# Start-up of layer 0: streaming x and the first forget-gate weights chunk by chunk, with the four first projections accumulated during the load

A Trainium2 kernel in Tile, reviewed for correctness before it was run.

## The reference

~~~python
import math
import jax, jax.numpy as jnp
from jax import lax
import numpy as np
D_MODEL = 1024
BATCH = 1
SEQ = 512
DEPTH = 2
DA_HEADS = 4
DA_QK_DIM = 64
DA_V_DIM = 2 * DA_QK_DIM
DA_QK_WIDTH = DA_HEADS * 2 * DA_QK_DIM
DA_WIDTH = DA_HEADS * DA_V_DIM
ROPE_THETA = 500000.0
ROT_DIM = DA_QK_DIM // 4
Q_BLOCK = 128
HG_HEADS = 4
HG_K_DIM = 128
HG_V_DIM = 128
HG_K_WIDTH = HG_HEADS * HG_K_DIM
HG_V_WIDTH = HG_HEADS * HG_V_DIM
HG_CHUNK = 64
FFN_HIDDEN = -(-8 * D_MODEL // (3 * 256)) * 256
NORM_EPS = 1e-6
IN_SIZES = (DA_QK_WIDTH, DA_QK_WIDTH, DA_WIDTH,
            HG_K_WIDTH, HG_K_WIDTH, HG_K_WIDTH, HG_V_WIDTH, HG_V_WIDTH,
            D_MODEL, D_MODEL)
IN_WIDTH = sum(IN_SIZES)
kernel_name = "hybrid_diffattn_hgrn2_gated_encoder"
def rmsnorm(x, gain):
    xf = x.astype(jnp.float32)
    y = xf * lax.rsqrt(jnp.mean(xf * xf, axis=-1, keepdims=True) + NORM_EPS)
    return (y * gain.astype(jnp.float32)).astype(x.dtype)
def split_columns(p):
    outs, start = [], 0
    for size in IN_SIZES:
        outs.append(p[..., start:start + size])
        start += size
    return outs
def rope_tables(positions):
    inv_freq = ROPE_THETA ** (-(jnp.arange(0, ROT_DIM, 2, dtype=jnp.float32) / ROT_DIM))
    ang = positions.astype(jnp.float32)[..., None] * inv_freq
    return jnp.cos(ang), jnp.sin(ang)
def apply_partial_rope(t, cos, sin):
    c = cos[:, :, None, None, :].astype(t.dtype)
    s = sin[:, :, None, None, :].astype(t.dtype)
    half = ROT_DIM // 2
    t1 = t[..., :half]
    t2 = t[..., half:ROT_DIM]
    rot = jnp.concatenate([t1 * c - t2 * s, t2 * c + t1 * s], axis=-1)
    return jnp.concatenate([rot, t[..., ROT_DIM:]], axis=-1)
def diff_attention(h_q, h_k, h_v, cos, sin, lam, norm_gain, layer):
    B, S, _ = h_q.shape
    q = h_q.reshape(B, S, DA_HEADS, 2, DA_QK_DIM)
    k = h_k.reshape(B, S, DA_HEADS, 2, DA_QK_DIM)
    v = h_v.reshape(B, S, DA_HEADS, DA_V_DIM)
    q = apply_partial_rope(q, cos, sin) * (DA_QK_DIM ** -0.5)
    k = apply_partial_rope(k, cos, sin)
    lam_init = 0.8 - 0.6 * math.exp(-0.3 * layer)
    l32 = lam.astype(jnp.float32)
    lam_full = (jnp.exp(jnp.sum(l32[0] * l32[1])) - jnp.exp(jnp.sum(l32[2] * l32[3]))
                + lam_init)
    nq = S // Q_BLOCK
    qb = q.reshape(B, nq, Q_BLOCK, DA_HEADS, 2, DA_QK_DIM).transpose(1, 0, 2, 3, 4, 5)
    def block(qi):
        s = jnp.einsum('bqhcd,bkhcd->bhcqk', qi, k).astype(jnp.float32)
        p = jax.nn.softmax(s, axis=-1)
        w = p[:, :, 0] - lam_full * p[:, :, 1]
        return jnp.einsum('bhqk,bkhv->bqhv', w.astype(v.dtype), v)
    o = lax.map(block, qb)
    o = o.transpose(1, 0, 2, 3, 4).reshape(B, S, DA_HEADS, DA_V_DIM)
    o = rmsnorm(o, norm_gain.reshape(DA_HEADS, DA_V_DIM)) * (1.0 - lam_init)
    return o.reshape(B, S, DA_WIDTH)
def hgrn_lower_bounds(lb_logits):
    p = jax.nn.softmax(lb_logits.astype(jnp.float32), axis=1)
    c = jnp.cumsum(p, axis=1)
    return c - c[:, :1]
def log_forget(z, lb):
    return jnp.logaddexp(jnp.log(lb), jnp.log1p(-lb) + jax.nn.log_sigmoid(z))
def chunk_scan(q, k, g, v):
    B, S, H, dk = q.shape
    dv = v.shape[-1]
    n = S // HG_CHUNK
    def to_chunks(t):
        return t.reshape(B, n, HG_CHUNK, H, t.shape[-1]).transpose(1, 0, 3, 2, 4)
    tril = jnp.tril(jnp.ones((HG_CHUNK, HG_CHUNK), dtype=bool))
    def step(state, inp):
        qc, kc, gc, vc = inp
        b = jnp.cumsum(gc, axis=2)
        inter = jnp.einsum('bhck,bhkv->bhcv', qc * jnp.exp(b), state)
        diff = b[:, :, :, None, :] - b[:, :, None, :, :]
        decay = jnp.exp(jnp.where(tril[:, :, None], diff, -jnp.inf))
        scores = jnp.einsum('bhtk,bhsk,bhtsk->bhts', qc, kc, decay)
        intra = jnp.einsum('bhts,bhsv->bhtv', scores, vc)
        b_last = b[:, :, -1, :]
        state = (jnp.exp(b_last)[..., None] * state
                 + jnp.einsum('bhck,bhcv->bhkv', kc * jnp.exp(b_last[:, :, None, :] - b), vc))
        return state, inter + intra
    s0 = jnp.zeros((B, H, dk, dv), jnp.float32)
    _, out = lax.scan(step, s0, (to_chunks(q), to_chunks(k), to_chunks(g), to_chunks(v)))
    return out.transpose(1, 0, 3, 2, 4).reshape(B, S, H, dv)
def hgrn2_bidirectional(h_q, h_ff, h_fb, h_i, h_g, lb_f, lb_b, norm_gain):
    B, S, _ = h_q.shape
    f32 = jnp.float32
    q = h_q.astype(f32).reshape(B, S, HG_HEADS, HG_K_DIM)
    v = h_i.astype(f32).reshape(B, S, HG_HEADS, HG_V_DIM)
    g_f = log_forget(h_ff.astype(f32).reshape(B, S, HG_HEADS, HG_K_DIM),
                     lb_f.reshape(HG_HEADS, HG_K_DIM))
    g_b = log_forget(h_fb.astype(f32).reshape(B, S, HG_HEADS, HG_K_DIM),
                     lb_b.reshape(HG_HEADS, HG_K_DIM))
    k_f = -jnp.expm1(g_f)
    k_b = -jnp.expm1(g_b)
    out_f = chunk_scan(q, k_f, g_f, v)
    out_b = chunk_scan(q[:, ::-1], k_b[:, ::-1], g_b[:, ::-1], v[:, ::-1])[:, ::-1]
    o = rmsnorm(out_f + out_b, norm_gain.reshape(HG_HEADS, HG_V_DIM))
    o = o * jax.nn.sigmoid(h_g.astype(f32).reshape(B, S, HG_HEADS, HG_V_DIM))
    return o.reshape(B, S, HG_V_WIDTH).astype(h_q.dtype)
def setup_inputs(seed: int = 0) -> dict:
    key = jax.random.key(seed)
    ks = jax.random.split(key, 18)
    nrm = jax.random.normal
    f32 = jnp.float32
    x = nrm(ks[0], (BATCH, SEQ, D_MODEL), f32)
    offset = jax.random.randint(ks[1], (BATCH, 1), 0, 1024, dtype=jnp.int32)
    positions = offset + jnp.arange(SEQ, dtype=jnp.int32)[None, :]
    w_in = nrm(ks[2], (DEPTH, D_MODEL, IN_WIDTH), f32) * D_MODEL ** -0.5
    da_lambda = nrm(ks[3], (DEPTH, 4, DA_QK_DIM), f32) * 0.1
    da_norm = 1.0 + 0.02 * nrm(ks[4], (DEPTH, DA_WIDTH), f32)
    hg_lb_logits = 0.5 * nrm(ks[5], (2, DEPTH, HG_K_WIDTH), f32)
    hg_norm = 1.0 + 0.02 * nrm(ks[6], (DEPTH, HG_V_WIDTH), f32)
    w_a = nrm(ks[7], (DEPTH, DA_WIDTH, D_MODEL), f32) * DA_WIDTH ** -0.5
    w_b = nrm(ks[8], (DEPTH, HG_V_WIDTH, D_MODEL), f32) * HG_V_WIDTH ** -0.5
    w_o = nrm(ks[9], (DEPTH, D_MODEL, D_MODEL), f32) * D_MODEL ** -0.5
    attn_norm = 1.0 + 0.02 * nrm(ks[10], (DEPTH, D_MODEL), f32)
    ffn_norm = 1.0 + 0.02 * nrm(ks[11], (DEPTH, D_MODEL), f32)
    w_gate = nrm(ks[12], (DEPTH, D_MODEL, FFN_HIDDEN), f32) * D_MODEL ** -0.5
    w_up = nrm(ks[13], (DEPTH, D_MODEL, FFN_HIDDEN), f32) * D_MODEL ** -0.5
    w_down = nrm(ks[14], (DEPTH, FFN_HIDDEN, D_MODEL), f32) * FFN_HIDDEN ** -0.5
    final_norm = 1.0 + 0.02 * nrm(ks[15], (D_MODEL,), f32)
    return {"x": x, "positions": positions, "w_in": w_in, "da_lambda": da_lambda,
            "da_norm": da_norm, "hg_lb_logits": hg_lb_logits, "hg_norm": hg_norm,
            "w_a": w_a, "w_b": w_b, "w_o": w_o, "attn_norm": attn_norm,
            "ffn_norm": ffn_norm, "w_gate": w_gate, "w_up": w_up, "w_down": w_down,
            "final_norm": final_norm}
def reference(x, positions, w_in, da_lambda, da_norm, hg_lb_logits, hg_norm, w_a, w_b,
              w_o, attn_norm, ffn_norm, w_gate, w_up, w_down, final_norm):
    cos, sin = rope_tables(positions)
    lbs = hgrn_lower_bounds(hg_lb_logits)
    for layer in range(DEPTH):
        h = rmsnorm(x, attn_norm[layer])
        proj = h @ w_in[layer]
        (a_q, a_k, a_v, b_q, b_ff, b_fb, b_i, b_g, gate_a, gate_b) = split_columns(proj)
        y_a = diff_attention(a_q, a_k, a_v, cos, sin, da_lambda[layer], da_norm[layer],
                             layer) @ w_a[layer]
        y_b = hgrn2_bidirectional(b_q, b_ff, b_fb, b_i, b_g,
                                  lbs[0, layer].astype(x.dtype).astype(jnp.float32),
                                  lbs[1, layer].astype(x.dtype).astype(jnp.float32),
                                  hg_norm[layer]) @ w_b[layer]
        merged = jax.nn.sigmoid(gate_a) * y_a + jax.nn.sigmoid(gate_b) * y_b
        x = x + merged @ w_o[layer]
        h = rmsnorm(x, ffn_norm[layer])
        x = x + (jax.nn.silu(h @ w_gate[layer]) * (h @ w_up[layer])) @ w_down[layer]
    return rmsnorm(x, final_norm)
_drawn_inputs = setup_inputs
def setup_inputs(seed=0):
    import zlib
    import numpy as np
    out = dict(_drawn_inputs(seed))
    spreads = {}
    factors = {'da_norm': 4.741, 'hg_norm': 6.614, 'ffn_norm': 2.972, 'final_norm': 2.865}
    for name, (base, spread) in spreads.items():
        noise = np.random.default_rng([zlib.crc32(name.encode()), seed]).standard_normal(out[name].shape)
        drawn = base * np.exp(spread * noise) if base else spread * noise
        out[name] = __import__('jax').numpy.asarray(drawn.astype(out[name].dtype))
    for name, factor in factors.items():
        out[name] = (out[name] * factor).astype(out[name].dtype)
    return out
~~~

## The kernel before

This version passed the check below.

Parts that the change does not touch are left out, as marked.

~~~python
import math
from contextlib import ExitStack
import concourse.bass as bass
import concourse.tile as tile
from concourse import mybir
from concourse.masks import make_identity
from concourse._compat import with_exitstack
F32 = mybir.dt.float32
F32R = mybir.dt.float32r
I32 = mybir.dt.int32
I8 = mybir.dt.int8
AF = mybir.ActivationFunctionType
ALU = mybir.AluOpType
AX = mybir.AxisListType
PSUM = bass.MemoryType.PSUM
P = 128
D = 1024
DC = D // P
T = 512
TC = T // P
LAYERS = 2
HEADS = 4
FFN = 2816
FC = FFN // P
EPS = 1e-6
THETA = 500000.0
ROT = 16
FAC = 4
A_Q, A_K, A_V, B_Q, B_FF, B_FB, B_I, B_G, G_A, G_B = (
    0, 512, 1024, 1536, 2048, 2560, 3072, 3584, 4096, 5120)
V_ATT, V_FFN, V_DA, V_HG, V_LB = 0, 16, 32, 40, 48
# ... lines 32 to 35 left out
def kernel_body(
# ... lines 37 to 40 left out
    positions: bass.AP,
    w_in: bass.AP,
    da_lambda: bass.AP,
    w_a: bass.AP,
# ... lines 45 to 51 left out
):
    nc = tc.nc
    PE, DVE, ACT, POOL = nc.tensor, nc.vector, nc.scalar, nc.gpsimd
    load = nc.sync.dma_start
    urgent = tc.high_priority
    def act(o, i, func, bias=None, scale=None, accum=None):
        kw = {}
        if bias is not None:
            kw["bias"] = bias
        if scale is not None:
            kw["scale"] = scale
        if accum is not None:
            kw["accum_out"] = accum
        return ACT.activation(o, i, func, **kw)
    def tt(o, a, b, op):
        return DVE.tensor_tensor(o, a, b, op)
    def stt(o, a, s, b, op0, op1):
        return DVE.scalar_tensor_tensor(o, a, s, b, op0, op1)
    def tsc(o, a, s1, s2, op0, op1=None):
        if op1 is None:
            return DVE.tensor_scalar(o, a, s1, None, op0)
        return DVE.tensor_scalar(o, a, s1, s2, op0, op1)
    def split_act(src, hi, lo):
        return ACT.copy(hi, src), tt(lo, src, hi.bitcast(F32), ALU.subtract)
    def behind(ins, other):
        tc.add_manual_dep(ins.ins, other.ins.name,
                          mybir.DependencyInfo(mybir.DependencyClass.NoSync, mybir.DependencyReason.DATA),
                          reason="keep the tensor engine from waiting")
    cp = ctx.enter_context(tc.tile_pool(name="const", bufs=1))
    wp = ctx.enter_context(tc.tile_pool(name="wraw", bufs=2))
    hp = ctx.enter_context(tc.tile_pool(name="wsplit", bufs=3))
    pm = ctx.enter_context(tc.tile_pool(name="pmain", bufs=4, space=PSUM))
    pside = ctx.enter_context(tc.tile_pool(name="pside", bufs=4, space=PSUM))
    sm = ctx.enter_context(tc.tile_pool(name="small", bufs=2))
    def bank(name="s"):
        return pside.tile([P, T], F32, tag="s", name=name)
    def mbank(name="m"):
        return pm.tile([P, T], F32, tag="m", name=name)
    ident = cp.tile([P, P], F32, name="ident")
    make_identity(nc, ident)
    ones = cp.tile([P, P], F32, name="ones")
    DVE.memset(ones, 1.0)
    ones_r = cp.tile([P, P], F32R, name="ones_r")
    DVE.tensor_copy(ones_r, ones)
    fixed = cp.tile([P, 2], F32, name="fixed")
    eps, one = fixed[:, 0:1], fixed[:, 1:2]
    DVE.memset(eps, EPS)
    DVE.memset(one, 1.0)
    seg = cp.tile([P, 8 * 65], F32, name="seg")
    DVE.memset(seg, 1.0)
    DVE.memset(seg.rearrange("p (b c) -> p b c", c=65)[:, :, 0:1], 0.0)
    masks = cp.tile([P, 5, P], I8, name="masks")
    vecs = cp.tile([P, 64], F32, name="vecs")
    cos = cp.tile([P, TC, 8], F32, name="cos")
    sin = cp.tile([P, TC, 8], F32, name="sin")
    dcoef = cp.tile([P, LAYERS, 2], F32, name="dcoef")
    lbt = cp.tile([P, 8], F32, name="lbt")
    ln1m = cp.tile([P, 8], F32, name="ln1m")
    dgain = cp.tile([P, 8], F32, name="dgain")
    rcol = cp.tile([P, TC], F32, name="rcol")
    rcol8 = cp.tile([P, TC], F32, name="rcol8")
    xT = cp.tile([P, DC, T], F32, name="xT")
    hh = cp.tile([P, DC, T], F32R, tag="hh", name="hh")
    hl = cp.tile([P, DC, T], F32R, tag="hl", name="hl")
    rbc = cp.tile([P, T], F32, name="rbc")
    sacc = cp.tile([P, T], F32, name="sacc")
    ready = {}
    def normed(src, c, gain):
        hi = act(hh[:, c, :], src, AF.Copy, scale=gain)
        return hi, stt(hl[:, c, :], src, gain, hh[:, c, :].bitcast(F32), ALU.mult, ALU.subtract)
    def squares(c, first):
        if first:
            act(sacc, xT[:, c, :], AF.Square)
        else:
            sq = sm.tile([P, T], F32, tag="sq", name="sq")
            act(sq, xT[:, c, :], AF.Square)
            tt(sacc, sacc, sq, ALU.add)
    def absorb(c, gain, first):
        normed(xT[:, c, :], c, gain)
        squares(c, first)
    def rsqrt_mean(o, ps, n):
        act(o, ps, AF.Ln, bias=eps, scale=1.0 / n)
        return act(o, o, AF.Exp, scale=-0.5)
    def row_scale(cols):
        sh = sm.tile([P, T], F32R, tag="sqh", name="sqh", bufs=1)
        sl = sm.tile([P, T], F32R, tag="sql", name="sql", bufs=1)
        _, mark = split_act(sacc, sh, sl)
        ps = bank("ssx")
        behind(PE.matmul(ps, ones_r, sh, start=True, stop=False), mark)
        PE.matmul(ps, ones_r, sl, start=False, stop=True)
        done = rsqrt_mean(rbc, ps, D)
        if cols:
            pt = bank("rt")
            for i in range(TC):
                PE.transpose(pt[:, i * P:(i + 1) * P], rbc[:, i * P:(i + 1) * P], ident)
            DVE.tensor_copy(rcol, pt.rearrange("p (i c) -> p i c", c=P)[:, :, 0])
            tsc(rcol8, rcol, 0.125, None, ALU.mult)
        return done
    def wload(src):
        _, k, c = src.shape
        raw = wp.tile([P, 2048], F32, tag="raw", name="raw")
        v = raw[:, :k * c].rearrange("p (k c) -> p k c", c=c)
        load(v, src)
        return v
    def wsplit(v):
        _, k, c = v.shape
        hi = hp.tile([P, 1024], F32R, tag="hi", name="hi")[:, :k * c].rearrange("p (k c) -> p k c", c=c)
        lo = hp.tile([P, 1024], F32R, tag="lo", name="lo")[:, :k * c].rearrange("p (k c) -> p k c", c=c)
        split_act(v, hi, lo)
        return hi, lo
    def rows(w, k0, nk, c0, n):
        return w[k0 * P:(k0 + nk) * P, c0:c0 + n].rearrange("(k p) c -> p k c", p=P)
    def mm3(ps, lh, ll, rh, rl, start, stop):
        PE.matmul(ps, lh, rh, start=start, stop=False)
        PE.matmul(ps, lh, rl, start=False, stop=False)
        PE.matmul(ps, ll, rh, start=False, stop=stop)
    def project_fm(w, cols, evac, k=DC, ah=None, al=None):
        ah = hh if ah is None else ah
        al = hl if al is None else al
        width = 2048 // k
        i = 0
        while i < len(cols):
            n = 1
            parts = ready.pop(cols[i], None)
            if parts is None:
                while n * P < width and i + n < len(cols) and cols[i + n] == cols[i] + n * P:
                    n += 1
                with urgent():
                    raw = wload(rows(w, 0, k, cols[i], n * P))
            for j in range(n):
                with urgent():
                    wh, wl = parts or wsplit(raw[:, :, j * P:(j + 1) * P])
                ps = mbank()
                for c in range(k):
                    mm3(ps, wh[:, c, :], wl[:, c, :], ah[:, c, :], al[:, c, :], c == 0, c == k - 1)
                with urgent():
                    evac(i + j, ps)
            i += n
    def project_tm(w, c0, evac):
        ps = [mbank() for _ in range(TC)]
        for g in range(2):
            with urgent():
                raw = wload(rows(w, 4 * g, 4, c0, 512))
            for s in range(2):
                with urgent():
                    wh, wl = wsplit(raw[:, 2 * s:2 * s + 2, :])
                for t in range(TC):
                    for j in range(2):
                        c = 4 * g + 2 * s + j
                        tok = slice(t * P, (t + 1) * P)
                        mm3(ps[t], hh[:, c, tok], hl[:, c, tok], wh[:, j, :], wl[:, j, :],
                            c == 0, c == DC - 1)
        for t in range(TC):
            with urgent():
                evac(t, ps[t])
    lnexp = ACT.preload_act_table_set("natural_log_exp_and_others")
    for j in range(5):
        b = 1 << j
        m = masks[:, j, :]
        POOL.memset(m, 1)
        POOL.affine_select(out=m, in_=m, pattern=[[-b, P // b], [0, b]], base=0, channel_multiplier=1,
                           compare_op=ALU.is_ge, fill=0)
        POOL.affine_select(out=m, in_=m, pattern=[[b, P // b], [0, b]], base=b - 1, channel_multiplier=-1,
                           compare_op=ALU.is_ge, fill=0)
    with tc.tile_pool(name="init", bufs=1, reuse_waits="tile") as ip:
        posi = ip.tile([P, TC], I32, name="posi")
        lam = ip.tile([P, 512], F32, name="lam")
        chunks = lambda c, n: load(xT[:, c:c + n, :], x[c * P:(c + n) * P, :].rearrange("(c p) t -> p c t", p=P))
        scale = lambda c, n: norms.extend(normed(xT[:, i, :], i, vecs[:, V_ATT + i:V_ATT + i + 1])
                                          for i in range(c, c + n))
        norms = []
        with urgent():
            ACT.dma_start(vecs, small)
            first = [wp.tile([P, 2048], F32, tag="raw", name="raw")[:, :DC * P].rearrange("p (k c) -> p k c", c=P)
                     for _ in range(2)]
            chunks(0, 1)
            load(first[0][:, 0:4, :], rows(w_in[0], 0, 4, B_FF, P))
            load(first[0][:, 4:8, :], rows(w_in[0], 4, 4, B_FF, P))
            chunks(1, 2)
            chunks(3, 2)
            load(first[1], rows(w_in[0], 0, DC, B_FF + P, P))
            chunks(5, 3)
            load(posi, positions.rearrange("o (c p) -> p (o c)", p=P))
        load(lam, da_lambda.rearrange("l a b -> (l a b)").unsqueeze(0).to_broadcast([P, 512]))
        with urgent():
            for i in range(2):
                ready[B_FF + i * P] = [hp.tile([P, 1024], F32R, tag=tag, name=tag).rearrange("p (k c) -> p k c", c=P)
                                       for tag in ("hi", "lo")]
            def split(i, k0, n):
                hi, lo = ready[B_FF + i * P]
                k = slice(k0, k0 + n)
                norms.append(split_act(first[i][:, k, :], hi[:, k, :], lo[:, k, :]))
            split(0, 0, 4)
            scale(0, 2)
            split(0, 4, 4)
            scale(2, 2)
            split(1, 0, 4)
            scale(4, 2)
            split(1, 4, 4)
            scale(6, 2)
            for a, b in zip(norms, norms[1:]):
                for j in range(2):
                    behind(b[j], a[j])
        with tc.issue_after(norms[-1][1].ins):
            for c in range(DC):
                squares(c, c == 0)
            lv = lam.rearrange("p (g j e) -> p g j e", j=2, e=64)
            lp = ip.tile([P, 4, 64], F32, name="lp")
            tt(lp, lv[:, :, 0, :], lv[:, :, 1, :], ALU.mult)
            ls = ip.tile([P, 4], F32, name="ls")
            DVE.tensor_reduce(ls, lp, AX.X, ALU.add)
            act(ls, ls, AF.Exp)
            for l in range(LAYERS):
                lam_init = 0.8 - 0.6 * math.exp(-0.3 * l)
                DVE.memset(dcoef[:, l, 0:1], 1.0)
                tt(dcoef[:, l, 1:2], ls[:, 2 * l + 1:2 * l + 2], ls[:, 2 * l:2 * l + 1], ALU.subtract)
                tsc(dcoef[:, l, 1:2], dcoef[:, l, 1:2], -lam_init, None, ALU.add)
                tsc(dgain[:, 4 * l:4 * l + 4], vecs[:, V_DA + 4 * l:V_DA + 4 * l + 4],
                    1.0 - lam_init, None, ALU.mult)
            lg = vecs[:, V_LB:V_LB + 16].rearrange("p (d l h) -> p d l h", d=2, l=2)
            sme = ip.tile([P, 2, 2, 4], F32, name="sme")
            smx = ip.tile([P, 2, 4], F32, name="smx")
            tt(smx, lg[:, :, 0, :], lg[:, :, 1, :], ALU.max)
            for l in range(2):
                tt(sme[:, :, l, :], lg[:, :, l, :], smx, ALU.subtract)
            sme_f = sme.rearrange("p d l h -> p (d l h)")
            act(sme_f, sme_f, AF.Exp)
            tt(smx, sme[:, :, 0, :], sme[:, :, 1, :], ALU.add)
            smx_f = smx.rearrange("p d h -> p (d h)")
            DVE.reciprocal(smx_f, smx_f)
            for l in range(2):
                tt(sme[:, :, l, :], sme[:, :, l, :], smx, ALU.mult)
            lbv = lbt.rearrange("p (d h) -> p d h", d=2)
            tt(lbv, sme[:, :, 0, :], sme[:, :, 1, :], ALU.add)
            tt(lbv, lbv, sme[:, :, 0, :], ALU.subtract)
            act(ln1m, lbt, AF.Ln, bias=one, scale=-1.0)
            scaled_in = row_scale(True)
            sins = []
            invf = ip.tile([P, 8], F32, name="invf")
            for i in range(8):
                DVE.memset(invf[:, i:i + 1], THETA ** (-2.0 * i / ROT))
            posf = ip.tile([P, TC], F32, name="posf")
            DVE.tensor_copy(posf, posi)
            ang = ip.tile([P, TC, 8], F32, name="ang")
            tt(ang, posf.unsqueeze(2).to_broadcast([P, TC, 8]),
# ... lines 297 to 305 left out
            for dst, quarter in ((sin, 0.0), (cos, 0.25)):
                n = ip.tile([P, 32], F32, tag="n", name="n")
                nh = ip.tile([P, 32], F32, tag="nh", name="nh")
                r = ip.tile([P, 32], F32, tag="r", name="r")
# ... lines 310 to 313 left out
                tsc(nh, nh, -magic, 256.0, ALU.add, ALU.mult)
                tt(n, n, nh, ALU.subtract)
                stt(r, nh, -c1, ang, ALU.mult, ALU.add)
                for part, c in ((n, c1), (nh, c2), (n, c2), (nh, c3), (n, c3), (nh, c4), (n, c4)):
                    stt(r, part, -c, r, ALU.mult, ALU.add)
                if quarter:
                    tsc(r, r, 0.5 * math.pi, None, ALU.add)
                tsc(r, r, lim, -lim, ALU.min, ALU.max)
                with tc.issue_after(scaled_in.ins):
                    sins.append(act(dst.rearrange("p a b -> p (a b)"), r, AF.Sin))
            with tc.issue_after(sins[-1].ins):
                lnexp = ACT.preload_act_table_set("natural_log_exp_and_others")
    def sigmoid(v):
        act(v, v, AF.Exp, scale=-1.0)
        act(v, v, AF.Ln, bias=one)
        return act(v, v, AF.Exp, scale=-1.0)
    def head_squares(ps):
        sq = sm.tile([P, T], F32, tag="sq", name="hsq")
        act(sq, ps, AF.Square)
        sh = sm.tile([P, T], F32R, tag="sqh", name="sqh", bufs=1)
        sl = sm.tile([P, T], F32R, tag="sql", name="sql", bufs=1)
        first = ACT.copy(sh, sq)
        tt(sl, sq, sh.bitcast(F32), ALU.subtract)
        return (ps, sq, sh, sl), first
    def head_norm(ps, sq, sh, sl, gain, mark):
        ss = bank("hss")
        mm = PE.matmul(ss, ones_r, sh, start=True, stop=False)
        if mark is not None:
            behind(mm, mark)
        PE.matmul(ss, ones_r, sl, start=False, stop=True)
        rsqrt_mean(sq, ss, P)
        stt(sq, ps, gain, sq, ALU.mult, ALU.mult)
        return sq
    def hgrn_head(l, h, q, z, sg, vB, oh, ol, hgp):
        flat = lambda v: v.rearrange("p d c -> p (d c)")
        blocks = lambda v: v.rearrange("p (b c) -> p b c", c=64)
        lk = hgp.tile([P, 2, T], F32, tag="lk", name="lk")
        cum = hgp.tile([P, 2, 8, 65], F32, tag="cum", name="cum")
        DVE.memset(cum[:, :, :, 0:1], 0.0)
        g16 = cum.rearrange("p d b c -> p (d b) c")[:, :, 1:65]
        lk16, z16 = blocks(flat(lk)), blocks(flat(z))
        act(lk, z, AF.Abs)
        act(lk, lk, AF.Exp, scale=-1.0)
        act(lk, lk, AF.Ln, bias=one)
        if l == 0:
            stt(g16, z16, 0.0, lk16, ALU.min, ALU.subtract)
            tt(lk16, g16, z16, ALU.subtract)
        else:
            stt(flat(lk), flat(z), 0.0, flat(lk), ALU.min, ALU.subtract)
            for d in range(2):
                col = slice(4 * d + h, 4 * d + h + 1)
                tsc(lk[:, d, :], lk[:, d, :], ln1m[:, col], None, ALU.add)
            act(g16, lk16, AF.Exp)
            for d in range(2):
                col = slice(4 * d + h, 4 * d + h + 1)
                act(cum[:, d, :, 1:65], cum[:, d, :, 1:65], AF.Ln, bias=lbt[:, col])
            tt(g16, g16, lk16, ALU.max)
            tt(lk, lk, z, ALU.subtract)
        kk = z
        act(kk, lk, AF.Exp)
# ... lines 374 to 388 left out
        pre = sm.tile([P, 2, 4, 2], F32, tag="pre", name="pre")
        suf = sm.tile([P, 2, 4, 2], F32, tag="suf", name="suf")
        dec = sm.tile([P, 2, 4], F32, tag="dec", name="dec")
# ... lines 392 to 397 left out
        def chunk_states(d):
            f = hgp.tile([P, 2, T], F32, tag="fac", name="fs", bufs=FAC)
            early, late = slice(0, 6), slice(2, 8)
            span = lambda v, r: v[:, d].rearrange("p b two -> p (b two)")[:, r].unsqueeze(2).to_broadcast([P, 6, 64])
            Q, K = blocks(f[:, 0, :]), blocks(f[:, 1, :])
# ... lines 403 to 415 left out
        def turned(f, kc):
# ... lines 417 to 420 left out
            kt = hgp.tile([P, 3, P], F32, tag="kt", name="kt")
            return kt, ACT.copy(kt.rearrange("p i c -> p (i c)"), pt[:, :3 * P])
        def states(d, kt, kc, *marks):
# ... lines 424 to 429 left out
            S = hgp.tile([P, 3, P], F32, tag=f"S{d}", name="S")
# ... lines 431 to 438 left out
        def level(L):
            f = hgp.tile([P, 2, T], F32, tag="fac", name="fl", bufs=FAC)
            Q, K = blocks(f[:, 0, :]), blocks(f[:, 1, :])
# ... lines 442 to 462 left out
        A = hgp.tile([P, TC, P], F32, tag="A", name="A")
# ... lines 464 to 485 left out
        for L in (64, 32, 16, 8, 4, 2):
            *kq, mark = level(L)
            if L == 32:
                S = [states(0, kf, fk, turn, mark), states(1, kb, bk, turn, mark)]
# ... lines 490 to 492 left out
        kh = hgp.tile([P, 2, T], F32R, tag="fac", name="kh", bufs=FAC)
        kl = hgp.tile([P, 2, T], F32R, tag="fac", name="kl", bufs=FAC)
# ... lines 495 to 524 left out
    def rope(v, tp):
# ... lines 526 to 529 left out
        tmp = tp.tile([P, 2, T], F32, tag="e", name="rp", bufs=2).rearrange("p a (b t g e) -> p (a b) t g e", b=2, t=TC, e=8)
# ... lines 531 to 534 left out
        tt(d, x1, sb, ALU.mult)
        tt(x1, a, b, ALU.subtract)
        tt(x2, c, d, ALU.add)
    def attention(l, aq, ak, avh, avl, oh, ol, ap):
        def operands(h):
            half = [slice(0, 64), slice(64, 128)]
            turned = []
            for src in (aq, ak):
                pt = bank("qkt")
                for t in range(TC):
                    PE.transpose(pt[:, t * P:(t + 1) * P], src[:, t, h * P:(h + 1) * P], ident)
                turned.append(pt)
            q2 = ap.tile([P, 2, T], F32R, tag="q2", name="q2", bufs=1)
            ka = ap.tile([P, 2, T], F32R, tag="ka", name="ka", bufs=1)
            kb = ap.tile([P, 2, T], F32R, tag="kb", name="kb", bufs=1)
            for pt, dst, swapped in ((turned[0], q2, None), (turned[1], ka, kb)):
                for c in range(2):
                    own, other = half[c], half[1 - c]
                    hi = dst[own, c, :]
                    ACT.copy(hi, pt[own, :])
                    mark = tt(dst[other, c, :], pt[own, :], hi.bitcast(F32), ALU.subtract)
                    if swapped is not None:
                        ACT.copy(swapped[other, c, :], pt[own, :])
                        mark = tt(swapped[own, c, :], pt[own, :], hi.bitcast(F32), ALU.subtract)
            return (q2, ka, kb), mark
        def exps(q2, ka, kb, t, mark):
            tok = slice(t * P, (t + 1) * P)
            nm = sm.tile([P, 2], F32, tag="nm", name="nm")
            den = sm.tile([P, 2], F32, tag="den", name="den")
            e = ap.tile([P, 2, T], F32, tag="e", name="e", bufs=2)
            ps = [bank("qk") for c in range(2)]
            for c in range(2):
                mm = PE.matmul(ps[c], q2[:, c, tok], ka[:, c, :], start=True, stop=False)
                if t == 0 and c == 0:
                    behind(mm, mark)
                PE.matmul(ps[c], q2[:, c, tok], kb[:, c, :], start=False, stop=True)
            for c in range(2):
                DVE.tensor_reduce(nm[:, c:c + 1], ps[c], AX.X, ALU.max, negate=True)
                mark = act(e[:, c, :], ps[c], AF.Exp, bias=nm[:, c:c + 1], accum=den[:, c:c + 1])
            return e, den, mark
        def weights(e, den):
            DVE.reciprocal(den, den)
            tt(den, den, dcoef[:, l, :], ALU.mult)
            tsc(e[:, 1, :], e[:, 1, :], den[:, 1:2], None, ALU.mult)
            return stt(e[:, 0, :], e[:, 0, :], den[:, 0:1], e[:, 1, :], ALU.mult, ALU.add)
        def values(h, wh, wl, mark):
            po = bank("ao")
            hc = slice(h * P, (h + 1) * P)
            for s in range(TC):
                if s == 0 and mark is not None:
                    behind(PE.matmul(po, avh[:, s, hc], wh[:, s, :], start=True, stop=False), mark)
                    PE.matmul(po, avh[:, s, hc], wl[:, s, :], start=False, stop=False)
                    PE.matmul(po, avl[:, s, hc], wh[:, s, :], start=False, stop=False)
                else:
                    mm3(po, avh[:, s, hc], avl[:, s, hc], wh[:, s, :], wl[:, s, :], s == 0, s == TC - 1)
            return head_squares(po)[0]
        def finish(h, parts, mark):
            o = head_norm(*parts, dgain[:, 4 * l + h:4 * l + h + 1], mark)
            split_act(o, oh[:, h, :], ol[:, h, :])
        todo = [(h, t) for h in range(HEADS) for t in range(TC)]
        ops, mark = operands(0)
        e, den, _ = exps(*ops, 0, mark)
        for n, (h, t) in enumerate(todo):
            mark = weights(e, den)
            if t == 0:
                if h:
                    parts = values(h - 1, wh, wl, mark)
                wh = ap.tile([P, TC, T], F32R, tag="wh", name="wh", bufs=1)
                wl = ap.tile([P, TC, T], F32R, tag="wl", name="wl", bufs=1)
            elif t == 1 and h:
                finish(h - 1, parts, mark)
            w, mark = e, None
            if n + 1 < len(todo):
                if t == TC - 1:
                    ops, mark = operands(h + 1)
                e, den, mark = exps(*ops, todo[n + 1][1], mark)
            pt = bank("wt")
            for s in range(TC):
                tr = PE.transpose(pt[:, s * P:(s + 1) * P], w[:, 0, s * P:(s + 1) * P], ident)
                if mark is not None:
                    behind(tr, mark)
            tok = slice(t * P, (t + 1) * P)
            split_act(pt.rearrange("p (s c) -> p s c", c=P), wh[:, :, tok], wl[:, :, tok])
        finish(HEADS - 1, values(HEADS - 1, wh, wl, None), None)
    last_silu = None
    for l in range(LAYERS):
        win = w_in[l]
        an = [vecs[:, V_FFN + 8 * l + c:V_FFN + 8 * l + c + 1] for c in range(DC)]
        with ExitStack() as mix:
            gp = mix.enter_context(tc.tile_pool(name=f"mix{l}", bufs=1, reuse_waits="tile"))
            obh = gp.tile([P, HEADS, T], F32R, tag="obh", name="obh")
            obl = gp.tile([P, HEADS, T], F32R, tag="obl", name="obl")
            aq = gp.tile([P, TC, 512], F32, name="aq")
            ak = gp.tile([P, TC, 512], F32, name="ak")
            gb = gp.tile([P, DC, T], F32, name="gb")
            def to_tm(dst, sc):
                return lambda t, ps: act(dst[:, t, :], ps, AF.Copy, scale=sc[:, t:t + 1])
            def scaled(dst):
                return lambda i, ps: tt(dst(i), ps, rbc, ALU.mult)
            def gate_b(i0):
                project_fm(win, [G_B + (i0 + i) * P for i in range(4)], scaled(lambda i: gb[:, i0 + i, :]))
                for i in range(i0, i0 + 4):
                    sigmoid(gb[:, i, :])
            with tc.tile_pool(name=f"hgrn{l}", bufs=2, reuse_waits="tile") as hgp:
                vB = hgp.tile([P, TC, 512], F32, name="vB", bufs=1)
                heads = {}
                def gates_in(h0):
                    for h in (h0, h0 + 1):
                        heads[h] = (hgp.tile([P, T], F32, tag="q", name="q"),
                                    hgp.tile([P, 2, T], F32, tag="z", name="z"),
                                    hgp.tile([P, T], F32, tag="sg", name="sg"))
                    for d, c0 in ((0, B_FF), (1, B_FB)):
                        project_fm(win, [c0 + h0 * P, c0 + (h0 + 1) * P],
                                   scaled(lambda i: heads[h0 + i][1][:, d, :]))
                    project_fm(win, [B_Q + h0 * P, B_Q + (h0 + 1) * P], scaled(lambda i: heads[h0 + i][0]))
                def gates_out(h0):
                    project_fm(win, [B_G + h0 * P, B_G + (h0 + 1) * P], scaled(lambda i: heads[h0 + i][2]))
                def run(h):
                    hgrn_head(l, h, *heads[h], vB, obh[:, h, :], obl[:, h, :], hgp)
                gates_in(0)
                project_tm(win, B_I, to_tm(vB, rcol))
                gates_out(0)
                with tc.issue_after(lnexp.ins):
                    run(0)
                run(1)
                project_tm(win, A_Q, to_tm(aq, rcol8))
                gates_in(2)
                gates_out(2)
                run(2)
                run(3)
                project_tm(win, A_K, to_tm(ak, rcol))
                gate_b(0)
            with tc.tile_pool(name=f"merge{l}", bufs=1, reuse_waits="tile") as gm, ExitStack() as late:
                oah = gm.tile([P, HEADS, T], F32R, name="oah")
                oal = gm.tile([P, HEADS, T], F32R, name="oal")
                avh = gm.tile([P, TC, 512], F32R, name="avh")
                avl = gm.tile([P, TC, 512], F32R, name="avl")
                def values(t, ps):
                    act(avh[:, t, :], ps, AF.Copy, scale=rcol[:, t:t + 1])
                    stt(avl[:, t, :], ps, rcol[:, t:t + 1], avh[:, t, :].bitcast(F32), ALU.mult, ALU.subtract)
                project_tm(win, A_V, values)
                with tc.tile_pool(name=f"attn{l}", bufs=1, reuse_waits="tile") as ap:
                    rope(aq, ap)
                    rope(ak, ap)
                    attention(l, aq, ak, avh, avl, oah, oal, ap)
                    gate_b(4)
                    project_fm(w_b[l], [i * P for i in range(DC)],
                               lambda i, ps: tt(gb[:, i, :], gb[:, i, :], ps, ALU.mult),
                               k=4, ah=obh, al=obl)
                    ga = [gp.tile([P, HEADS, T], F32, tag=tag, name="ga") for tag in ("obh", "obl")]
                    for j in range(2):
                        project_fm(win, [G_A + (4 * j + i) * P for i in range(4)], scaled(lambda i: ga[j][:, i, :]))
                        for i in range(4):
                            sigmoid(ga[j][:, i, :])
                mp = late.enter_context(tc.tile_pool(name=f"mrg{l}", bufs=1, reuse_waits="tile"))
                mh = mp.tile([P, DC, T], F32R, name="mh")
                ml = mp.tile([P, DC, T], F32R, name="ml")
                def merge(i, ps):
                    g = ga[i // 4][:, i % 4, :]
                    tt(g, g, ps, ALU.mult)
                    tt(gb[:, i, :], gb[:, i, :], g, ALU.add)
                    split_act(gb[:, i, :], mh[:, i, :], ml[:, i, :])
                project_fm(w_a[l], [i * P for i in range(DC)], merge, k=4, ah=oah, al=oal)
                def residual(i, ps):
                    tt(xT[:, i, :], xT[:, i, :], ps, ALU.add)
                    absorb(i, an[i], i == 0)
                project_fm(w_o[l], [i * P for i in range(DC)], residual, ah=mh, al=ml)
                row_scale(False)
        with tc.tile_pool(name=f"ffn{l}", bufs=2, reuse_waits="tile") as fp:
            gh = fp.tile([P, FC, T], F32R, name="gh", bufs=1)
            gl = fp.tile([P, FC, T], F32R, name="gl", bufs=1)
            for f0 in range(0, FC, 2):
                with urgent():
                    rg = wload(rows(w_gate[l], 0, DC, f0 * P, 256))
                    ru = wload(rows(w_up[l], 0, DC, f0 * P, 256))
                for f in (f0, f0 + 1):
                    c0 = slice((f - f0) * P, (f - f0 + 1) * P)
                    tmp = []
                    for raw in (rg, ru):
                        with urgent():
                            wh, wl = wsplit(raw[:, :, c0])
                        ps = mbank()
                        for c in range(DC):
                            mm3(ps, wh[:, c, :], wl[:, c, :], hh[:, c, :], hl[:, c, :], c == 0, c == DC - 1)
                        s = fp.tile([P, T], F32, tag=f"gu{len(tmp)}", name="gu")
                        with urgent():
                            tt(s, ps, rbc, ALU.mult)
                            if not tmp:
                                last_silu = act(s, s, AF.Silu)
                        tmp.append(s)
                    with urgent():
                        tt(tmp[0], tmp[0], tmp[1], ALU.mult)
                        split_act(tmp[0], gh[:, f, :], gl[:, f, :])
            with tc.issue_after(last_silu.ins):
                lnexp = ACT.preload_act_table_set("natural_log_exp_and_others")
            groups = [(0, 8), (8, 8), (16, 6)]
            if l < LAYERS - 1:
                nn = [vecs[:, V_ATT + 8 * (l + 1) + c:V_ATT + 8 * (l + 1) + c + 1] for c in range(DC)]
                for c0 in range(0, DC, 2):
                    ps = [mbank(), mbank()]
                    for k0, nk in groups:
                        with urgent():
                            raw = wload(rows(w_down[l], k0, nk, c0 * P, 256))
                        for j in range(2):
                            with urgent():
                                wh, wl = wsplit(raw[:, :, j * P:(j + 1) * P])
                            for k in range(nk):
                                f = k0 + k
                                mm3(ps[j], wh[:, k, :], wl[:, k, :], gh[:, f, :], gl[:, f, :],
                                    f == 0, f == FC - 1)
                    for j in range(2):
                        with urgent():
                            tt(xT[:, c0 + j, :], xT[:, c0 + j, :], ps[j], ALU.add)
                            absorb(c0 + j, nn[c0 + j], c0 + j == 0)
                with tc.issue_after(lnexp.ins):
                    row_scale(True)
            else:
                xt = cp.tile([P, TC, D], F32, tag="hh", name="xt")
                fng = cp.tile([P, D], F32, tag="hl", name="fng")
                load(fng, final_norm.unsqueeze(0).to_broadcast([P, D]))
                for t in range(TC):
                    for half in range(2):
                        pt = bank("xt")
                        for c in range(4):
                            PE.transpose(pt[:, c * P:(c + 1) * P],
                                         xT[:, 4 * half + c, t * P:(t + 1) * P], ident)
                        ACT.copy(xt[:, t, half * 512:(half + 1) * 512], pt)
                ps = [[mbank(), mbank()] if t < 2 else [bank(), bank()] for t in range(TC)]
                order = [(k, t, half) for k in range(FC - 3) for t in range(TC) for half in range(2)]
                order += [(k, t, half) for t in range(TC) for half in range(2) for k in range(FC - 3, FC)]
# ... lines 765 to 775 left out
                for t in range(TC):
                    ss = sm.tile([P, 2], F32, tag="fss", name="fss")
                    v = [xt[:, t, half * 512:(half + 1) * 512] for half in range(2)]
                    for half in range(2):
                        tt(v[half], v[half], ps[t][half], ALU.add)
                        sq = sm.tile([P, T], F32, tag="sq", name="sqf")
# ... lines 782 to 791 left out
_INS = ['x', 'small', 'positions', 'w_in', 'da_lambda', 'w_a', 'w_b', 'w_o', 'w_gate', 'w_up', 'w_down', 'final_norm']
_OUTS = [((1, 512, 1024), 'float32')]
# ... lines 794 to 798 left out
def kernel(**inputs):
# ... lines 800 to 807 left out
    for name in _INS:
        a = _np.ascontiguousarray(inputs[name])
        arrays[f"in_{name}_dram"] = a
        args.append(nc.dram_tensor(f"in_{name}_dram", a.shape, _mybir.dt.from_np(a.dtype), kind="ExternalInput").ap())
    for i, (shape, dtype) in enumerate(_OUTS):
        dt = _mybir.dt.from_np(_np.dtype(dtype))
        args.append(nc.dram_tensor(f"out_{i}_dram", shape, dt, kind="ExternalOutput").ap())
# ... lines 815 to 820 left out
~~~

## The change

The kernel's start is limited by the load of x and of the first weights. The new code brings in x and the head 0 and 1 columns of both forget gates one 128-row chunk at a time. It splits each chunk into high and low parts as it lands and accumulates four projections at once in four PSUM banks, so the tensor engine starts with the first chunk. The squares for the norm are folded into the same ordered ACT and DVE streams, and for the forget gates `gates_in(0)` of layer 0 only has to scale the four finished banks.

~~~diff
--- before.py
+++ after.py
@@ -114,9 +114,8 @@
     hh = cp.tile([P, DC, T], F32R, tag="hh", name="hh")
     hl = cp.tile([P, DC, T], F32R, tag="hl", name="hl")
     rbc = cp.tile([P, T], F32, name="rbc")
     sacc = cp.tile([P, T], F32, name="sacc")
-    ready = {}
     def normed(src, c, gain):
         hi = act(hh[:, c, :], src, AF.Copy, scale=gain)
         return hi, stt(hl[:, c, :], src, gain, hh[:, c, :].bitcast(F32), ALU.mult, ALU.subtract)
     def squares(c, first):
@@ -171,17 +170,15 @@
         width = 2048 // k
         i = 0
         while i < len(cols):
             n = 1
-            parts = ready.pop(cols[i], None)
-            if parts is None:
-                while n * P < width and i + n < len(cols) and cols[i + n] == cols[i] + n * P:
-                    n += 1
-                with urgent():
-                    raw = wload(rows(w, 0, k, cols[i], n * P))
+            while n * P < width and i + n < len(cols) and cols[i + n] == cols[i] + n * P:
+                n += 1
+            with urgent():
+                raw = wload(rows(w, 0, k, cols[i], n * P))
             for j in range(n):
                 with urgent():
-                    wh, wl = parts or wsplit(raw[:, :, j * P:(j + 1) * P])
+                    wh, wl = wsplit(raw[:, :, j * P:(j + 1) * P])
                 ps = mbank()
                 for c in range(k):
                     mm3(ps, wh[:, c, :], wl[:, c, :], ah[:, c, :], al[:, c, :], c == 0, c == k - 1)
                 with urgent():
@@ -215,47 +212,45 @@
                            compare_op=ALU.is_ge, fill=0)
     with tc.tile_pool(name="init", bufs=1, reuse_waits="tile") as ip:
         posi = ip.tile([P, TC], I32, name="posi")
         lam = ip.tile([P, 512], F32, name="lam")
-        chunks = lambda c, n: load(xT[:, c:c + n, :], x[c * P:(c + n) * P, :].rearrange("(c p) t -> p c t", p=P))
-        scale = lambda c, n: norms.extend(normed(xT[:, i, :], i, vecs[:, V_ATT + i:V_ATT + i + 1])
-                                          for i in range(c, c + n))
-        norms = []
+        raws = []
         with urgent():
             ACT.dma_start(vecs, small)
-            first = [wp.tile([P, 2048], F32, tag="raw", name="raw")[:, :DC * P].rearrange("p (k c) -> p k c", c=P)
-                     for _ in range(2)]
-            chunks(0, 1)
-            load(first[0][:, 0:4, :], rows(w_in[0], 0, 4, B_FF, P))
-            load(first[0][:, 4:8, :], rows(w_in[0], 4, 4, B_FF, P))
-            chunks(1, 2)
-            chunks(3, 2)
-            load(first[1], rows(w_in[0], 0, DC, B_FF + P, P))
-            chunks(5, 3)
+            for c in range(DC):
+                if c % 4 == 0:
+                    raw = wp.tile([P, 2048], F32, tag="raw", name="raw").rearrange("p (k d c) -> p k d c", k=4, d=2)
+                load(xT[:, c, :], x[c * P:(c + 1) * P, :])
+                src = w_in[0][c * P:(c + 1) * P, B_FF:B_FF + 2 * 512].rearrange("p (d c) -> p d c", d=2)[:, :, 0:2 * P]
+                (ACT if c < 2 else nc.sync).dma_start(raw[:, c % 4], src)
+                raws.append(raw[:, c % 4])
             load(posi, positions.rearrange("o (c p) -> p (o c)", p=P))
         load(lam, da_lambda.rearrange("l a b -> (l a b)").unsqueeze(0).to_broadcast([P, 512]))
+        norms = []
+        first = [mbank(), mbank(), bank("m"), bank("m")]
+        for c in range(DC):
+            with urgent():
+                if c % 2 == 0:
+                    hi, lo = [hp.tile([P, 1024], F32R, tag=tag, name=tag).rearrange("p (k d c) -> p k d c", k=2, d=2)
+                              for tag in ("hi", "lo")]
+                wh, wl = hi[:, c % 2], lo[:, c % 2]
+                gain = vecs[:, V_ATT + c:V_ATT + c + 1]
+                norms.append((act(hh[:, c, :], xT[:, c, :], AF.Copy, scale=gain), DVE.tensor_copy(wh, raws[c])))
+                sq = sm.tile([P, T], F32, tag="sq", name="sq") if c else sacc
+                norms.append((act(sq, xT[:, c, :], AF.Square),
+                              stt(hl[:, c, :], xT[:, c, :], gain, hh[:, c, :].bitcast(F32), ALU.mult, ALU.subtract)))
+                norms.append((None, tt(wl, raws[c], wh.bitcast(F32), ALU.subtract)))
+                if c:
+                    norms.append((None, tt(sacc, sacc, sq, ALU.add)))
+            for i in range(4):
+                cs = slice(i % 2 * P, (i % 2 + 1) * P)
+                mm3(first[i], wh[:, i // 2, cs], wl[:, i // 2, cs], hh[:, c, :], hl[:, c, :], c == 0, c == DC - 1)
         with urgent():
-            for i in range(2):
-                ready[B_FF + i * P] = [hp.tile([P, 1024], F32R, tag=tag, name=tag).rearrange("p (k c) -> p k c", c=P)
-                                       for tag in ("hi", "lo")]
-            def split(i, k0, n):
-                hi, lo = ready[B_FF + i * P]
-                k = slice(k0, k0 + n)
-                norms.append(split_act(first[i][:, k, :], hi[:, k, :], lo[:, k, :]))
-            split(0, 0, 4)
-            scale(0, 2)
-            split(0, 4, 4)
-            scale(2, 2)
-            split(1, 0, 4)
-            scale(4, 2)
-            split(1, 4, 4)
-            scale(6, 2)
-            for a, b in zip(norms, norms[1:]):
-                for j in range(2):
-                    behind(b[j], a[j])
+            for j in range(2):
+                queue = [n[j] for n in norms if n[j] is not None]
+                for a, b in zip(queue, queue[1:]):
+                    behind(b, a)
         with tc.issue_after(norms[-1][1].ins):
-            for c in range(DC):
-                squares(c, c == 0)
             lv = lam.rearrange("p (g j e) -> p g j e", j=2, e=64)
             lp = ip.tile([P, 4, 64], F32, name="lp")
             tt(lp, lv[:, :, 0, :], lv[:, :, 1, :], ALU.mult)
             ls = ip.tile([P, 4], F32, name="ls")
@@ -642,11 +637,17 @@
                     for h in (h0, h0 + 1):
                         heads[h] = (hgp.tile([P, T], F32, tag="q", name="q"),
                                     hgp.tile([P, 2, T], F32, tag="z", name="z"),
                                     hgp.tile([P, T], F32, tag="sg", name="sg"))
-                    for d, c0 in ((0, B_FF), (1, B_FB)):
-                        project_fm(win, [c0 + h0 * P, c0 + (h0 + 1) * P],
-                                   scaled(lambda i: heads[h0 + i][1][:, d, :]))
+                    if first:
+                        with urgent():
+                            for i, ps in enumerate(first):
+                                scaled(lambda _: heads[i % 2][1][:, i // 2, :])(0, ps)
+                        first.clear()
+                    else:
+                        for d, c0 in ((0, B_FF), (1, B_FB)):
+                            project_fm(win, [c0 + h0 * P, c0 + (h0 + 1) * P],
+                                       scaled(lambda i: heads[h0 + i][1][:, d, :]))
                     project_fm(win, [B_Q + h0 * P, B_Q + (h0 + 1) * P], scaled(lambda i: heads[h0 + i][0]))
                 def gates_out(h0):
                     project_fm(win, [B_G + h0 * P, B_G + (h0 + 1) * P], scaled(lambda i: heads[h0 + i][2]))
                 def run(h):
~~~

## The check

The check is the build for the chip, then a run in the instruction-level simulator with its race detector on. The run must end, and the outputs must be finite and agree with the reference within bounds. The ways it can end:

A. it passes
B. a data race: two accesses to the same memory (SBUF, PSUM or DRAM) that nothing orders, a PSUM bank conflict among them
C. a semaphore race: a wait that different increments can meet, or an increment or clear that is not ordered with a wait and can change what the wait sees
D. deadlock or hang: instructions wait on each other for ever, whether the build finds the cycle, the simulator stops, or the run times out
E. NaN or inf turns up in an output or on the way
F. wrong values: finite, but they differ from the reference by more than the check allows
G. a read of memory that was never written or still holds another tile's data, or an access out of bounds
H. the build refuses the kernel: no space, an operand or instruction that the hardware rules do not allow, or a check of the builder such as low-precision accumulation
I. the chip stops the program with an error

## The review, before the run

**PSUM slots.** This is the largest structural risk. `first = [mbank(), mbank(), bank("m"), bank("m")]` holds two of the four `pm` slots and two of the four `pside` slots until `gates_in(0)` evacuates them.
- The evacuation needs `rbc`, which comes from `row_scale(True)`. That call takes `ssx` and `rt` from `pside`, so 2 + 2 = 4 slots and it fits exactly.
- The first writes to tag "s" come in code order: `first[2]`, `first[3]`, `ssx`, `rt`. No shown init line takes a further bank, and the hidden ones sit in angle reduction.
- The HGRN heads take `pside` banks only after their `z` is written, which is the evacuation itself.
- In `pm`, the two B_Q tiles take the other two slots. `project_tm` wants four and waits on evacuations that need only `rbc` and finished matmuls. No cycle.

**Accumulation.** The four groups are interleaved over `c`, each in its own whole bank, with `c == 0` as start and `c == DC - 1` as stop. One group's start cannot clear another's bits. Each bank gets 8 × 3 = 24 matmuls.

**Weight slots.** `raw` has two buffers and the loop makes two tiles, at c = 0 and c = 4. The third is the B_Q load, which waits for the DVE reads of chunks 0 to 3. `hi` and `lo` have three buffers and the loop makes four pairs. The copy at c = 6 waits for the matmuls of c = 0 and 1, whose operands all come earlier in both ordered queues.

**The ordered queues.** The ACT queue is `hh(c)`, Square(c). The DVE queue is copy `wh(c)`, `hl(c)`, `wl(c)`, add(c). Entry 0 of each tuple is always ACT or None and entry 1 is always DVE, so the `behind` edges stay on one engine and follow program order.
- With `sq` at two buffers, Square(3) waits for add(1). That add needs only Square(1), `hh(1)` and earlier DVE work.
- `hl(c)` needs `hh(c)`, which precedes Square(c) on ACT. No cycle.
- `norms[-1][1]` is the last `sacc` add, a DVE instruction, so `issue_after` has a valid anchor.

**Squares.** Chunk 0 writes `sacc` directly (`if c else sacc`), and the add runs only for `c` above 0. All eight chunks are counted once.

**Shapes and layout.** B_FB − B_FF = 512, so the `d=2` view cut to `0:2 * P` gives heads 0 and 1 of both gates, [128, 2, 256]. `raw[:, c % 4]` and `hi[:, c % 2]` have the same shape. `wh[:, i // 2, cs]` gives direction i // 2 and head i % 2, and the evacuation writes `heads[i % 2][1][:, i // 2, :]`, which matches. The lambda is called at once, so late binding of `i` does no harm.

**Use once.** `first.clear()` runs after the loop, so `gates_in(2)` and layer 1 take the ordinary branch. The other uses of the name `first` are parameters or locals of other functions. The only visible readers of `ready` are edited.

**DMA.** ACT and SP write disjoint quarters of one raw tile, and the tracked dependencies cover the readers. Transposition and casting are not involved. The Trainium skill's "DMA: Bandwidth & Descriptors" counts an SP or ACT DMA as hardware-generated, which allows plain copies.

**Numerics.** The high part of the weights is now rounded by `DVE.tensor_copy` rather than by `ACT.copy`. The DVE already writes F32R in `hl` and `ones_r`. The low part is computed from the stored bits through `wh.bitcast(F32)`. If the DVE rounds as ACT does, the split is the same as before. This place deserves the least trust: `ones_r` holds 1.0, so it does not show that a DVE copy rounds. The `hl` and `sl` writes depend on the same output conversion, however.

**Memory reuse.** Tiles of `mix0` may overlay closed init tiles and wait for them under `reuse_waits="tile"`. Init work needs nothing from the held banks. The activation functions used early are Copy and Square, as before.

Chances: A 86, B 2, C 1, D 4, E 1, F 3, G 1, H 2, I 0.

Forecast: A

## The result

The version passed the check. It also gave the right result on a Trainium2 chip.

## An earlier try

An earlier version of this change deadlocked:

~~~text
DeadlockException: Deadlock detected!
Tile cum_1434 (needed by I-1435, InstMemset from kernel.py::344) is waiting for a slot of tag 'cum' (without tag= or offset=, a tile's tag is its name) of pool 'hgrn0' (bufs=2); all of that tag's slots are held by cum_674, cum_865.
Tile pre_1451 (needed by I-1454, InstMemset from kernel.py::385) is waiting for a slot of tag 'pre' (without tag= or offset=, a tile's tag is its name) of pool 'small' (bufs=2); all of that tag's slots are held by pre_691, pre_882.
Tile raw_491 (needed by I-492, InstDMACopy from kernel.py::154) is waiting for a slot of tag 'raw' (without tag= or offset=, a tile's tag is its name) of pool 'wraw' (bufs=2); all of that tag's slots are held by raw_134, raw_425.
Tile fng_11189 (needed by I-11190, InstDMACopy from kernel.py::758) is waiting for a slot of tag 'hl' of pool 'const' (bufs=1); all of that tag's slots are held by hl_100.
Tile hi_191 (needed by I-194, InstTensorCopy from kernel.py::237) is waiting for a slot of tag 'hi' (without tag= or offset=, a tile's tag is its name) of pool 'wsplit' (bufs=3); all of that tag's slots are held by hi_145, hi_159, hi_175.
[cut]
~~~

From that version to this one:

~~~diff
--- before.py
+++ after.py
@@ -109,19 +109,18 @@
     ln1m = cp.tile([P, 8], F32, name="ln1m")
     dgain = cp.tile([P, 8], F32, name="dgain")
     rcol = cp.tile([P, TC], F32, name="rcol")
     rcol8 = cp.tile([P, TC], F32, name="rcol8")
     xT = cp.tile([P, DC, T], F32, name="xT")
     hh = cp.tile([P, DC, T], F32R, tag="hh", name="hh")
     hl = cp.tile([P, DC, T], F32R, tag="hl", name="hl")
     rbc = cp.tile([P, T], F32, name="rbc")
     sacc = cp.tile([P, T], F32, name="sacc")
-    first = []
     def normed(src, c, gain):
         hi = act(hh[:, c, :], src, AF.Copy, scale=gain)
         return hi, stt(hl[:, c, :], src, gain, hh[:, c, :].bitcast(F32), ALU.mult, ALU.subtract)
     def squares(c, first):
         if first:
             act(sacc, xT[:, c, :], AF.Square)
         else:
             sq = sm.tile([P, T], F32, tag="sq", name="sq")
             act(sq, xT[:, c, :], AF.Square)
@@ -208,46 +207,50 @@
         m = masks[:, j, :]
         POOL.memset(m, 1)
         POOL.affine_select(out=m, in_=m, pattern=[[-b, P // b], [0, b]], base=0, channel_multiplier=1,
                            compare_op=ALU.is_ge, fill=0)
         POOL.affine_select(out=m, in_=m, pattern=[[b, P // b], [0, b]], base=b - 1, channel_multiplier=-1,
                            compare_op=ALU.is_ge, fill=0)
     with tc.tile_pool(name="init", bufs=1, reuse_waits="tile") as ip:
         posi = ip.tile([P, TC], I32, name="posi")
         lam = ip.tile([P, 512], F32, name="lam")
+        raws = []
         with urgent():
             ACT.dma_start(vecs, small)
             for c in range(DC):
                 if c % 4 == 0:
                     raw = wp.tile([P, 2048], F32, tag="raw", name="raw").rearrange("p (k d c) -> p k d c", k=4, d=2)
                 load(xT[:, c, :], x[c * P:(c + 1) * P, :])
                 src = w_in[0][c * P:(c + 1) * P, B_FF:B_FF + 2 * 512].rearrange("p (d c) -> p d c", d=2)[:, :, 0:2 * P]
                 (ACT if c < 2 else nc.sync).dma_start(raw[:, c % 4], src)
-                first.append([raw[:, c % 4]])
+                raws.append(raw[:, c % 4])
             load(posi, positions.rearrange("o (c p) -> p (o c)", p=P))
         load(lam, da_lambda.rearrange("l a b -> (l a b)").unsqueeze(0).to_broadcast([P, 512]))
         norms = []
-        with urgent():
-            for c in range(DC):
+        first = [mbank(), mbank(), bank("m"), bank("m")]
+        for c in range(DC):
+            with urgent():
                 if c % 2 == 0:
                     hi, lo = [hp.tile([P, 1024], F32R, tag=tag, name=tag).rearrange("p (k d c) -> p k d c", k=2, d=2)
                               for tag in ("hi", "lo")]
+                wh, wl = hi[:, c % 2], lo[:, c % 2]
                 gain = vecs[:, V_ATT + c:V_ATT + c + 1]
-                one_hi, one_lo = hi[:, c % 2], lo[:, c % 2]
-                norms.append((act(hh[:, c, :], xT[:, c, :], AF.Copy, scale=gain),
-                              DVE.tensor_copy(one_hi, first[c][0])))
-                norms.append((act(sacc if c == 0 else (sq := sm.tile([P, T], F32, tag="sq", name="sq")),
-                                  xT[:, c, :], AF.Square),
+                norms.append((act(hh[:, c, :], xT[:, c, :], AF.Copy, scale=gain), DVE.tensor_copy(wh, raws[c])))
+                sq = sm.tile([P, T], F32, tag="sq", name="sq") if c else sacc
+                norms.append((act(sq, xT[:, c, :], AF.Square),
                               stt(hl[:, c, :], xT[:, c, :], gain, hh[:, c, :].bitcast(F32), ALU.mult, ALU.subtract)))
-                norms.append((None, tt(one_lo, first[c][0], one_hi.bitcast(F32), ALU.subtract)))
+                norms.append((None, tt(wl, raws[c], wh.bitcast(F32), ALU.subtract)))
                 if c:
                     norms.append((None, tt(sacc, sacc, sq, ALU.add)))
-                first[c] = one_hi, one_lo
+            for i in range(4):
+                cs = slice(i % 2 * P, (i % 2 + 1) * P)
+                mm3(first[i], wh[:, i // 2, cs], wl[:, i // 2, cs], hh[:, c, :], hl[:, c, :], c == 0, c == DC - 1)
+        with urgent():
             for j in range(2):
                 queue = [n[j] for n in norms if n[j] is not None]
                 for a, b in zip(queue, queue[1:]):
                     behind(b, a)
         with tc.issue_after(norms[-1][1].ins):
             lv = lam.rearrange("p (g j e) -> p g j e", j=2, e=64)
             lp = ip.tile([P, 4, 64], F32, name="lp")
             tt(lp, lv[:, :, 0, :], lv[:, :, 1, :], ALU.mult)
             ls = ip.tile([P, 4], F32, name="ls")
@@ -630,28 +633,22 @@
             with tc.tile_pool(name=f"hgrn{l}", bufs=2, reuse_waits="tile") as hgp:
                 vB = hgp.tile([P, TC, 512], F32, name="vB", bufs=1)
                 heads = {}
                 def gates_in(h0):
                     for h in (h0, h0 + 1):
                         heads[h] = (hgp.tile([P, T], F32, tag="q", name="q"),
                                     hgp.tile([P, 2, T], F32, tag="z", name="z"),
                                     hgp.tile([P, T], F32, tag="sg", name="sg"))
                     if first:
-                        ps = [mbank(), mbank(), bank(), bank()]
-                        for c, (wh, wl) in enumerate(first):
-                            for i in range(4):
-                                cs = slice(i % 2 * P, (i % 2 + 1) * P)
-                                mm3(ps[i], wh[:, i // 2, cs], wl[:, i // 2, cs], hh[:, c, :], hl[:, c, :],
-                                    c == 0, c == DC - 1)
+                        with urgent():
+                            for i, ps in enumerate(first):
+                                scaled(lambda _: heads[i % 2][1][:, i // 2, :])(0, ps)
                         first.clear()
-                        with urgent():
-                            for i in range(4):
-                                scaled(lambda _: heads[i % 2][1][:, i // 2, :])(0, ps[i])
                     else:
                         for d, c0 in ((0, B_FF), (1, B_FB)):
                             project_fm(win, [c0 + h0 * P, c0 + (h0 + 1) * P],
                                        scaled(lambda i: heads[h0 + i][1][:, d, :]))
                     project_fm(win, [B_Q + h0 * P, B_Q + (h0 + 1) * P], scaled(lambda i: heads[h0 + i][0]))
                 def gates_out(h0):
                     project_fm(win, [B_G + h0 * P, B_G + (h0 + 1) * P], scaled(lambda i: heads[h0 + i][2]))
                 def run(h):
                     hgrn_head(l, h, *heads[h], vB, obh[:, h, :], obl[:, h, :], hgp)
~~~

## Which parts matter

Each of these was run through the same check:

- the change without its part at lines 118 to 118 (from `ready = {}`) of the kernel before: passed the check

## Why

The version passes because each weight tile's readers are now issued inside the loop that fills the tiles. The earlier try points to this.

**The earlier deadlock, counted.** Its init loop made hi/lo tiles at c = 0, 2, 4, 6, four pairs against three slots. The listing names four `hi` tiles at distances 14, 16 and 16. The first gap is shorter by two, which fits chunk 0 having no `sq` tile and no add.

So `hi_145`, `hi_159` and `hi_175` are the holders from c = 0, 2 and 4, and `hi_191` is the waiter from c = 6. After it come `lo`, the `hh` activation, and I-194, an `InstTensorCopy`: the high copy of chunk 6.

In code order the holders come first, then the waiter, then `row_scale(True)`, and last the matmuls in `gates_in` that read the holders. `hi_145` is free only after all four groups have read chunks 0 and 1. Two of those groups wrote into `bank()` tiles, whose first write follows `ssx` and `rt` in code.

Tiles of one tag are first written in code order, so these matmuls waited for `ssx`. `ssx` needs `sacc`, `sacc` needs the adds of chunks 6 and 7, and the `behind` edges put those adds after I-194. That closes the cycle. The `raw`, `cum`, `pre` and `fng` lines fit as consequences.

**This version.** `mm3(first[i], wh[:, i // 2, cs], ...)` stands in the loop. The first writes to tag "s" run `first[2]`, `first[3]`, `ssx`, `rt`. For its slot, the copy at c = 6 waits for the readers of chunks 0 and 1: the matmuls, whose operands precede it in the DVE and ACT queues, and the `wl` subtractions, which precede it in the DVE queue. Moving only the four bank calls up would not help, because a slot is given at the first write (not run).

**PSUM count.** `first` holds two `pside` slots until evacuation. Evacuation needs `rbc`, which needs `ssx`, and two slots remain. With all four `first` banks in `pside`, `ssx` would wait for an evacuation that waits for `rbc` (not run).

**Accumulation.** Each group owns a whole bank, starts at `c == 0` and stops at `c == DC - 1`, with 24 matmuls. The Trainium skill's "PSUM — Partial Sum Buffer" says a starting matmul clears status bits over its own bank only. Interleaved starts therefore do not disturb one another.

**Layout.** The fill order is direction `i // 2`, head `i % 2`, and the evacuation writes `heads[i % 2][1][:, i // 2, :]`. Swapping the two indices would give finite wrong values (not run).

**Numbers.** `wl` is the raw value minus `wh.bitcast(F32)`, the stored high part. `sacc` is written by chunk 0 and added to by the other seven.

**Inert part.** Keeping `ready = {}` also passed, so its removal plays no part in the result.

**Not settled.** The tool text is cut and shows no line for tag "s", so that link is reasoned from the slot rule. The fix moved the bank calls, the matmuls and the urgent blocks together, and no run separates them. Whether the DVE copy rounds bit for bit as `ACT.copy` does is not shown; the result is only within bounds.

## On a chip

The chip run gave the right result, so values are settled for that run; no timing is shown, so the gain from the earlier start is open. By the Trainium skill's "PSUM — Partial Sum Buffer", two engines on one bank and quadrant at once raise an error on silicon; in the code each held bank is written only by matmuls and read by the DVE after its last one.

## The review in hindsight

The forecast was right, and two steps decided it. One is "The first writes to tag "s" come in code order: `first[2]`, `first[3]`, `ssx`, `rt`." The other is "The copy at c = 6 waits for the matmuls of c = 0 and 1, whose operands all come earlier in both ordered queues."

The first of these two links is the one that fails in the earlier try, where the matmuls stood after `row_scale`. The review kept them in separate paragraphs and did not say that the slot argument for `hi` depends on the order of the side banks. Had it joined them, it could have named the arrangement that deadlocked in the earlier try.

The place it trusted least, the rounding of `DVE.tensor_copy` into F32R, did not push the result past the bounds. The closer call was the four weight pairs against three slots, which the review closed correctly in two sentences.

## What to carry to other kernels

When a loop fills more tiles of a tag than the pool has slots, find the readers that release the first tile and check that they can run before the fill that needs its slot. Follow those readers into their own output tiles: a PSUM tile first written later in code than another tile of its tag inherits that tile's dependencies. Forced order edges on an engine count as links in such a cycle, so include them. Placing the consumer inside the producing loop is what accompanied the pass here.
